# A change to a kernel

A Trainium2 kernel in Tile. Each change is traced through the code before it is run; then its result is given, and at the end why.

## The inputs

From the reference program:

~~~python
D_MODEL = 2048
BATCH = 1
SEQ = 256
DEPTH = 1
N_HEADS = 16
HEAD_DIM = 128
D_LIN = N_HEADS * HEAD_DIM
CONV_QKV = 4
CHUNK = 64
POOL_WINDOWS = (2, 4, 8, 16)
N_POOL_GROUPS = len(POOL_WINDOWS)
D_POOL = D_MODEL
POOL_GROUP_DIM = D_POOL // N_POOL_GROUPS
D_FF = 5632
CONV_FFN = 3
EPS = 1e-6
D_IN_PROJ = 4 * D_LIN + 2 * N_HEADS + D_POOL + 2 * D_MODEL
kernel_name = "hybrid_gdn_pool_convglu_trunk"
_drawn_inputs = setup_inputs
def setup_inputs(seed: int = 0) -> dict:
    key = jax.random.key(seed)
    ks = jax.random.split(key, 20)
    f32 = jnp.float32
    def nrm(k, shape, scale):
        return jax.random.normal(k, shape, f32) * scale
    def gain(k, shape):
        return 1.0 + 0.02 * jax.random.normal(k, shape, f32)
    x = jax.random.normal(ks[0], (BATCH, SEQ, D_MODEL), f32)
    a_init = jax.random.uniform(ks[4], (DEPTH, N_HEADS), f32, 1.0, 16.0)
    dt = jnp.exp(jax.random.uniform(ks[5], (DEPTH, N_HEADS), f32, np.log(1e-3), np.log(1e-1)))
    dt_bias = dt + jnp.log(-jnp.expm1(-dt))
    return {
        "x": x,
        "norm_mix_w": gain(ks[1], (DEPTH, D_MODEL)),
        "w_in": nrm(ks[2], (DEPTH, D_MODEL, D_IN_PROJ), D_MODEL ** -0.5),
        "conv_qkv_w": nrm(ks[3], (DEPTH, CONV_QKV, 3 * D_LIN), CONV_QKV ** -0.5),
        "a_log": jnp.log(a_init),
        "dt_bias": dt_bias,
        "gdn_norm_w": gain(ks[6], (DEPTH, HEAD_DIM)),
        "pool_w": nrm(ks[7], (DEPTH, N_POOL_GROUPS, POOL_GROUP_DIM, POOL_GROUP_DIM), POOL_GROUP_DIM ** -0.5),
        "pool_scale": gain(ks[8], (DEPTH, D_POOL)),
        "w_out": nrm(ks[9], (DEPTH, D_MODEL, D_MODEL), D_MODEL ** -0.5),
        "norm_ffn_w": gain(ks[10], (DEPTH, D_MODEL)),
        "w_up": nrm(ks[11], (DEPTH, D_MODEL, 2 * D_FF), D_MODEL ** -0.5),
        "conv_ffn_w": nrm(ks[12], (DEPTH, CONV_FFN, D_FF), CONV_FFN ** -0.5),
        "conv_ffn_b": nrm(ks[13], (DEPTH, D_FF), 0.02),
        "w_down": nrm(ks[14], (DEPTH, D_FF, D_MODEL), D_FF ** -0.5),
        "norm_final_w": gain(ks[15], (D_MODEL,)),
    }
def setup_inputs(seed=0):
    import zlib
    import numpy as np
    out = dict(_drawn_inputs(seed))
    spreads = {}
    factors = {'norm_mix_w': 3.73,
     'gdn_norm_w': 26.761,
     'pool_scale': 22.147,
     'norm_ffn_w': 15.191,
     'conv_ffn_b': 21.378,
     'norm_final_w': 7.545}
    for name, (base, spread) in spreads.items():
        noise = np.random.default_rng([zlib.crc32(name.encode()), seed]).standard_normal(out[name].shape)
        drawn = base * np.exp(spread * noise) if base else spread * noise
        out[name] = __import__('jax').numpy.asarray(drawn.astype(out[name].dtype))
    for name, factor in factors.items():
        out[name] = (out[name] * factor).astype(out[name].dtype)
    return out
~~~

## The kernel

This version passes the check below. Parts that the changes do not touch are left out, as marked.

~~~python
from contextlib import ExitStack
import concourse.bass as bass
import concourse.tile as tile
from concourse import bass_utils, mybir
from concourse._compat import with_exitstack
F32 = mybir.dt.float32
F32R = mybir.dt.float32r
I32 = mybir.dt.int32
AF = mybir.ActivationFunctionType
ALU = mybir.AluOpType
P = 128
S = 256
D = 2048
NH = 16
KD = D // P
DFF = 5632
KF = DFF // P
EPS = 1e-6
WINDOWS = (2, 4, 8, 16)
PAD = 16
C_Q, C_K, C_V, C_Z = 0, 2048, 4096, 6144
C_B, C_P, C_GA, C_GB = 8192, 8224, 10272, 12320
B0 = 32
NR = P // B0
AHEAD = 2
WAIT = 5
LATE = (26, 24, 22, 18)
@with_exitstack
def kernel_body(
# ... lines 30 to 32 left out
    norm_mix_w: bass.AP,
    w_in: bass.AP,
    conv_qkv_w: bass.AP,
    a_log: bass.AP,
    dt_bias: bass.AP,
    gdn_norm_w: bass.AP,
    pool_w: bass.AP,
    pool_scale: bass.AP,
    w_out: bass.AP,
# ... lines 42 to 48 left out
):
    nc = tc.nc
    mm = nc.tensor.matmul
    cpool = ctx.enter_context(tc.tile_pool(name="cpool", bufs=1))
    big = ctx.enter_context(tc.tile_pool(name="big", bufs=1))
    wpool = ctx.enter_context(tc.tile_pool(name="wpool", bufs=3))
    dpool = ctx.enter_context(tc.tile_pool(name="dram", bufs=2, space=bass.MemoryType.DRAM))
    psm = ctx.enter_context(tc.tile_pool(name="psm", bufs=2, space=bass.MemoryType.PSUM))
    psg = ctx.enter_context(tc.tile_pool(name="psg", bufs=4, space=bass.MemoryType.PSUM))
    cnt = [0]
    def nm(s):
        cnt[0] += 1
        return f"{s}_{cnt[0]}"
    def pg(shape=(P, 512)):
        return psg.tile(list(shape), F32, tag="g", name=nm("psg"))
    def cols(w, base, nk):
        return [w[c * 256 : (c + 1) * 256, base : base + 512].rearrange("(k p) f -> p k f", p=P)
                for c in range(nk // 2)]
    srcs = []
    for g in range(4):
        for base in (C_K, C_Q, C_V, C_P, C_GB):
            srcs += cols(w_in[0], base + 512 * g, KD)
            if g == 0 and base == C_K:
                srcs += [w_in[0, c * 1024 : (c + 1) * 1024, C_B : C_B + P].rearrange("(k p) f -> p k f", p=P)
                         for c in range(2)]
        srcs += cols(pool_w[0, g], 0, 4)
        for base in (C_Z, C_GA):
            srcs += cols(w_in[0], base + 512 * g, KD)
    outw = [cols(w_out[0], 512 * c, KD) for c in range(4)]
    srcs += outw[0][:6] + outw[1][:6] + outw[0][6:] + outw[1][6:] + outw[2] + outw[3]
    for c in range(DFF // 512):
        srcs += cols(w_up[0], 512 * c, KD) + cols(w_up[0], DFF + 512 * c, KD)
    down = [cols(w_down[0], 512 * c, KF) for c in range(4)]
    LAST = KF // 2 - 1
    KEEP = (9, 12, 15, 18)
    kept = {}
    for kp in range(LAST):
        srcs += [down[c][kp] for c in range(4)]
        if kp in KEEP:
            kept[len(srcs)] = KEEP.index(kp)
            srcs.append(down[KEEP.index(kp)][LAST])
    made = []
    taken = [0]
# ... lines 92 to 94 left out
    HALVES = 2
    def weights(ahead=AHEAD):
        begin(taken[0] + ahead + 1)
        taken[0] += 1
        return made[taken[0] - 1]
    def load(n):
        while len(loads) < min(len(srcs), n):
            src = srcs[len(loads)]
            raw = wpool.tile(list(src.shape), F32, tag="raw", name=nm("raw"), bufs=4)
            for k in range(2) if len(loads) < HALVES else (slice(None),):
                last_load[0] = nc.sync.dma_start(raw[:, k], src[:, k]).ins
            loads.append(raw)
    def begin_half(n, k):
        if k == 0:
            made.append(tuple(wpool.tile([P, 2, 512], F32R, tag=tag, name=nm(tag)) for tag in ("whi", "wlo")))
        hi, lo = made[n]
        nc.scalar.copy(hi[:, k], loads[n][:, k])
        nc.vector.tensor_tensor(lo[:, k], loads[n][:, k], hi[:, k].bitcast(F32), op=ALU.subtract)
    def begin(n):
        while len(made) < min(len(srcs), n):
# ... lines 115 to 118 left out
            hi = wpool.tile(shape, F32R, tag="whi", name=nm("whi")) if keep is None else \
# ... lines 120 to 125 left out
            else:
                lo = wpool.tile(shape, F32R, tag="wlo", name=nm("wlo")) if keep is None else \
# ... lines 128 to 130 left out
    side_work = [iter(())]
    def side():
        next(side_work[0], None)
    def drain():
        for _ in side_work[0]:
            pass
    def pm():
        return psm.tile([P, 2, 512], F32, tag="m", name=nm("psm"))
    later = []
    def gemm_a(lh, ll, nk, steps=None, ps=None):
        ps = pm() if ps is None else ps
        for c in range(nk // 2) if steps is None else steps:
            if c == 1:
                while later:
                    later.pop(0)()
            hi, lo = weights()
            for kk in range(2):
                k = 2 * c + kk
                for t in range(2):
                    mm(ps[:, t, :], lh(k, t), hi[:, kk, :], start=(k == 0), stop=False)
                    mm(ps[:, t, :], ll(k, t), hi[:, kk, :], start=False, stop=False)
                    mm(ps[:, t, :], lh(k, t), lo[:, kk, :], start=False, stop=(k == nk - 1))
                side()
        return ps
# ... lines 155 to 172 left out
    def merged(ps, dst):
        for f in range(4):
            low_half = fp.tile([P, S], F32, tag="lh", bufs=3, name=nm("lh"))
            nc.scalar.copy(low_half, ps[f][:, 1, :])
            nc.vector.tensor_tensor(dst[:, f, :], ps[f][:, 0, :], low_half, op=ALU.add)
        return dst
    def turned(src):
        out = []
        for f2 in range(2):
            pt = pg([P, 2, S])
            for ff in range(2):
                f = 2 * f2 + ff
                for t in range(2):
                    nc.tensor.transpose(pt[:, ff, t * P : (t + 1) * P], src[:, t, f * P : (f + 1) * P], ident)
            out.append(pt)
        return out
    ones = cpool.tile([P, P], F32, name="ones")
    nc.gpsimd.memset(ones, 1.0)
    ident = cpool.tile([P, P], F32, name="ident")
    nc.gpsimd.affine_select(ident, ones, pattern=[[-1, P]], compare_op=ALU.is_equal, fill=0.0, base=0,
                            channel_multiplier=1)
    epsx = cpool.tile([P, 2], F32, name="epsx")
    nc.gpsimd.memset(epsx, -0.5)
    pr0 = pm()
    def runup(n):
        for _ in range(n):
            mm(pr0[:, 0, :P], ones, ones, start=True, stop=True)
    runup(9)
    def mtile(i, shape, dt, name):
        return big.tile(shape, dt, tag=f"m{i}", name=name)
    mix = tc.tile_pool(name="mix", bufs=1)
    mp = mix.__enter__()
    nmrows = mp.tile([KD, P], F32, tag="w1", name="nmrows")
    rows = nc.scalar.dma_start(nmrows, norm_mix_w[0].rearrange("(r p) -> r p", p=P))
    first = cpool.tile([P, 1], F32, name="first")
# ... lines 208 to 219 left out
    nmw = cpool.tile([P, KD], F32, name="nmw")
    xhl = big.tile([P, KD, 2, S], F32R, tag="xhl", name="xhl")
    xhi, xlo = xhl[:, :, 0, :], xhl[:, :, 1, :]
    def turn_x(c, ks=range(4)):
        pts = []
        for k in (4 * c + k for k in ks):
            pt = pg([P, S])
            for t in range(2):
                nc.tensor.transpose(pt[:, t * P : (t + 1) * P], x0[c][:, t, (k % 4) * P : (k % 4 + 1) * P], ident)
            pts.append((k, pt))
        return pts
    def parts_x(pts):
        for k, pt in pts:
            hi = nc.scalar.activation(xhi[:, k, :], pt, AF.Copy, scale=nmw[:, k : k + 1])
            lo = nc.vector.scalar_tensor_tensor(xlo[:, k, :], pt, nmw[:, k : k + 1], xhi[:, k, :].bitcast(F32),
                                                op0=ALU.mult, op1=ALU.subtract)
        return hi.ins, lo.ins
    ssq4 = cpool.tile([P, 2, 4], F32, tag="ssq4", name="ssq4a")
    def square_x(c):
        for t in range(2):
            junk = cpool.tile([P, 512], F32, tag="sqj", name=nm("junk"))
            nc.scalar.activation(junk, x0[c][:, t, :], AF.Square, accum_out=ssq4[:, t, c : c + 1])
    def xh(k, t):
        return xhi[:, k, t * P : (t + 1) * P]
    def xl(k, t):
        return xlo[:, k, t * P : (t + 1) * P]
    ps_k0 = pm()
    def products_k0(c, kks, hi, lo):
        for w, part in ((hi, xh), (hi, xl), (lo, xh)):
            for kk in kks:
                k = 2 * c + kk
                for t in range(2):
                    mm(ps_k0[:, t, :], part(k, t), w[:, kk, :], start=(k == 0 and w is hi and part is xh),
                       stop=(k == KD - 1 and w is lo))
    def tile_k0(c):
        products_k0(c, range(2), *weights(-1))
# ... lines 256 to 287 left out
    NV = 16 + KF
    V_FFN, V_CB = 0, 16
    vrows = mp.tile([NV, P], F32, tag="th", name="vrows")
    cqrows = mp.tile([96, 2, P], F32, tag="cy", bufs=2, name="cqrows")
    cfrows = mp.tile([66, 2, P], F32, tag="cy", bufs=2, name="cfrows")
    alb = cpool.tile([P, NH], F32, name="alb")
    dtb = cpool.tile([P, NH], F32, name="dtb")
    gwb = mp.tile([P, P], F32, name="gwb")
# ... lines 296 to 300 left out
        for off, n, src in ((V_FFN, 16, norm_ffn_w), (V_CB, KF, conv_ffn_b)):
# ... lines 302 to 305 left out
    vec = cpool.tile([P, NV], F32, name="vec")
# ... lines 307 to 309 left out
    cqw = cpool.tile([P, 192], F32, name="cqw")
# ... lines 311 to 314 left out
    cfw = cpool.tile([P, 132], F32, name="cfw")
# ... lines 316 to 319 left out
    def scales(g):
        psb = mp.tile([P, 512], F32, tag="psb", name=nm("psb"))
        with tc.issue_after(last_act):
            nc.scalar.dma_start(psb, pool_scale[0, 512 * g : 512 * g + 512].partition_broadcast(P))
        return psb
    last_pow = [None]
    def rstd_rows(ssq, dst):
        ms = cpool.tile([P, 2], F32, name=nm("ms"))
        nc.vector.tensor_scalar(ms, ssq, 1.0 / D, EPS, op0=ALU.mult, op1=ALU.add)
        rs = cpool.tile([P, 2], F32, name=nm("rs"))
# ... lines 330 to 332 left out
        pr = pg()
        for t in range(2):
            dg = cpool.tile([P, P], F32, tag="diag", bufs=2, name=nm("diag"))
# ... lines 336 to 339 left out
    ssq = cpool.tile([P, 2], F32, name="ssq")
    nc.vector.tensor_reduce(ssq, ssq4, axis=mybir.AxisListType.X, op=ALU.add)
    rs1 = rstd_rows(ssq, None)
    rsh = cpool.tile([P, 2], F32, name="rsh")
    nc.vector.tensor_scalar(rsh, rs1, 0.5, None, op0=ALU.mult)
    rsq = cpool.tile([P, 2], F32, name="rsq")
    nc.vector.tensor_scalar(rsq, rs1, 0.25, None, op0=ALU.mult)
    tri = mp.tile([P, P], F32, name="tri")
    nc.gpsimd.affine_select(tri, ones, pattern=[[1, P]], compare_op=ALU.is_ge, fill=0.0, base=0,
                            channel_multiplier=-1)
    low = mp.tile([P, P], F32, name="low")
    nc.gpsimd.affine_select(low, ones, pattern=[[-1, P]], compare_op=ALU.is_gt, fill=0.0, base=0,
                            channel_multiplier=1)
    lowr = mp.tile([P, P], F32R, name="lowr")
    nc.vector.tensor_copy(lowr, low)
    idb = mp.tile([P, 8, B0], F32, name="idb")
    for cq in range(4):
        pr = slice(32 * cq, 32 * cq + 32)
# ... lines 358 to 360 left out
    tio = mp.tile([P, PAD], F32, name="tio")
    nc.gpsimd.iota(tio, pattern=[[1, PAD]], base=1, channel_multiplier=0, allow_small_or_imprecise_dtypes=True)
    icnt = mp.tile([P, 4, PAD], F32, name="icnt")
# ... lines 364 to 366 left out
    id2 = mp.tile([64, 32], F32, name="id2")
    nc.vector.tensor_tensor(id2, ident[:64, 0:32], ident[:64, 32:64], op=ALU.add)
    sel = mp.tile([P, 4, 32], F32, name="sel")
# ... lines 370 to 374 left out
        hi, lo = weights()
        for kk in range(8):
            k = 8 * c + kk
            mm(pba, hi[:, kk, :], xhl[:, k], start=(k == 0), stop=(k == KD - 1))
    bat = mp.tile([64, 2, S], F32, tag="w2", name="bat")
# ... lines 380 to 384 left out
    bas = mp.tile([P, 2, 32], F32, name="bas")
    for t in range(2):
        nc.vector.tensor_scalar(bas[:, t, :], pbt[:, t, :], rs1[:, t : t + 1], None, op0=ALU.mult)
    beta = mp.tile([P, 2, NH], F32, name="beta")
    nc.scalar.activation(beta, bas[:, :, 0:NH], AF.Tanh, scale=0.5)
    nc.vector.tensor_scalar(beta, beta, 0.5, 0.5, op0=ALU.mult, op1=ALU.add)
    av = mp.tile([P, 2, NH], F32, name="av")
    nc.vector.tensor_tensor(av, bas[:, :, NH : 2 * NH], dtb.unsqueeze(1).to_broadcast([P, 2, NH]), op=ALU.add)
    na = mp.tile([P, 2, NH], F32, name="na")
    nc.vector.tensor_scalar(na, av, -1.0, None, op0=ALU.mult)
    nc.vector.tensor_tensor(na, na, av, op=ALU.min)
    uu = mp.tile([P, 2, NH], F32, name="uu")
    nc.scalar.activation(uu, na, AF.Exp)
    s1 = mp.tile([P, 2, NH], F32, name="s1")
# ... lines 399 to 401 left out
    s2 = mp.tile([P, 2, NH], F32, name="s2")
    nc.vector.tensor_tensor(s2, s1, s1, op=ALU.mult)
    lp = mp.tile([P, 2, NH], F32, name="lp")
# ... lines 405 to 411 left out
    ea = mp.tile([P, NH], F32, name="ea")
    nc.scalar.activation(ea, alb, AF.Exp)
    nc.vector.tensor_scalar(ea, ea, -1.0, None, op0=ALU.mult)
    glog = mp.tile([P, 2, NH], F32, name="glog")
    nc.vector.tensor_tensor(glog, lp, ea.unsqueeze(1).to_broadcast([P, 2, NH]), op=ALU.mult)
    ghi = mp.tile([P, 2, NH], F32R, name="ghi")
    nc.vector.tensor_copy(ghi, glog)
    glo = mp.tile([P, 2, NH], F32, name="glo")
# ... lines 420 to 422 left out
    tail = mp.tile([P, NH], F32, name="tail")
# ... lines 424 to 426 left out
    head = mp.tile([P, NH], F32, name="head")
    nc.scalar.activation(head, psh, AF.Exp)
    nhead = mp.tile([P, NH], F32, name="nhead")
    nc.vector.tensor_scalar(nhead, head, -1.0, None, op0=ALU.mult)
    Ta = mp.tile([P, 8, P], F32, name="T")
    TTa = mp.tile([P, 8, P], F32, name="TT")
    def fixed_parts():
        nc.gpsimd.memset(Ta, 0.0)
        nc.gpsimd.memset(TTa, 0.0)
    half = mp.tile([P, 2, 1], F32, name="half")
    nc.gpsimd.memset(half, 0.5)
    mhi = []
    mlo = []
    SH = 3
    vrow = dpool.tile([4, SH + S, 512], F32, tag="vrow", bufs=1, name="vrow")
    zr = mp.tile([P, 2, 512], F32, tag="mv", name="zr")
# ... lines 443 to 446 left out
    def evict(ps, by=None):
        by = rs1 if by is None else by
        e = mp.tile([P, 2, 512], F32, tag="ev", bufs=1, name=nm("ev"))
        for t in range(2):
            nc.scalar.activation(e[:, t, :], ps[:, t, :], AF.Copy, scale=by[:, t : t + 1])
        return e
    def v_taps(g):
        taps = []
        for n, tag in enumerate(("sz", "yb")):
            tp = mp.tile([P, 2, 512], F32, tag=tag, name=nm("taps"))
            for i in range(2):
                with tc.issue_after(last_load[0]):
                    nc.sync.dma_start(tp[:, i, :], conv_qkv_w[0, 2 * n + i, C_V + 512 * g : C_V + 512 * g + 512]
                                      .partition_broadcast(P))
                taps.append(tp[:, i, :].unsqueeze(1).to_broadcast([P, 2, 512]))
        taps_of[g] = taps
    taps_of = {}
    moved_of = {}
    def v_moved(e, g, vt):
        nc.vector.tensor_tensor(vt, e, taps_of[g][3], op=ALU.mult)
        moved_of[g] = []
        for j in (1, 2, 3):
            m = mp.tile([P, 2, 512], F32, name=nm("mv"), **(dict(tag="cy", bufs=2) if j < 3 else dict(tag="mv")))
            nc.sync.dma_start(m, vrow[g, SH - j : SH - j + S, :].rearrange("(t p) d -> p t d", p=P))
            moved_of[g].append(m)
    def v_conv(g, vt):
        vt = vt.rearrange("p t h d -> p t (h d)")
        for j, m in zip((2, 1, 0), moved_of[g]):
            nc.vector.tensor_tensor(m, m, taps_of[g][j], op=ALU.mult)
            nc.vector.tensor_tensor(vt, vt, m, op=ALU.add)
            yield
        th = mp.tile([P, 2, 512], F32, tag="th", name=nm("th"))
        nc.scalar.activation(th, vt, AF.Tanh)
        yield
        nc.vector.scalar_tensor_tensor(vt, th, 1.0, vt, op0=ALU.add, op1=ALU.mult)
        yield
    def conv_silu(e, kind, g, dst):
        pts = turned(e)
        y = mp.tile([P, 4, S], F32, tag="cy", bufs=2, name=nm("cy"))
        for f in range(4):
            r = kind * 16 + 4 * g + f
            gs = pts[f // 2][:, f % 2, :]
            def w(j):
                return cqw[:, j * 48 + r : j * 48 + r + 1]
            nc.scalar.activation(y[:, f, :], gs, AF.Copy, scale=w(3))
            for j in (2, 1, 0):
                s = 3 - j
                nc.vector.scalar_tensor_tensor(y[:, f, s:], gs[:, : S - s], w(j), y[:, f, s:],
                                               op0=ALU.mult, op1=ALU.add)
        th = mp.tile([P, 4, S], F32, tag="th", name=nm("th"))
        nc.scalar.activation(th, y, AF.Tanh)
        k_conv.append(nc.vector.scalar_tensor_tensor(dst, th, 1.0, y, op0=ALU.add, op1=ALU.mult).ins)
    k_conv = []
    ending = []
    def gdn(g, kq, vt, conv, res):
        ga0 = mp.tile([P, 4, 512], F32, tag="ga0", name=nm("ga0"))
        ga1 = mp.tile([P, 4, 256], F32, tag="ga1", name=nm("ga1"))
        ssk = mp.tile([P, 2, 4], F32, tag="ssk", name=nm("ssk"))
        nk = mp.tile([P, 2, 4], F32, tag="nk", name=nm("nk"))
        sj = mp.tile([P, 2, 4], F32, tag="sj", name=nm("sj"))
        dec0 = mp.tile([P, 4, P], F32, tag="dec0", name=nm("dec0"))
        dec1 = mp.tile([P, 4, P], F32, tag="dec1", name=nm("dec1"))
        for hp in range(2):
            h0 = 2 * hp
            rx = []
            for part, gp in (("h", ghi.bitcast(F32)), ("l", glo)):
                r0 = mp.tile([P, 2, P], F32R, tag="r0" + part, name=nm("r0"))
                r1 = mp.tile([P, 2, P], F32R, tag="r1" + part, name=nm("r1"))
# ... lines 515 to 531 left out
        for hp in range(2):
# ... lines 533 to 535 left out
            for h in (h0, h0 + 1):
# ... lines 537 to 540 left out
                jk = mp.tile([P, P], F32, tag="jk", name=nm("jk"))
# ... lines 542 to 566 left out
        def lt(h, t):
            return ga0[:, h, 0:P] if t == 0 else ga1[:, h, 0:P]
        cdd = dpool.tile([8, P, B0], F32, tag="cdd", name=nm("cdd"))
        for r in range(NR):
            rs = slice(B0 * r, B0 * (r + 1))
            for t, gt in ((0, ga0), (1, ga1)):
                nc.sync.dma_start(cdd[4 * t : 4 * t + 4, rs, :].rearrange("q p i -> p q i"), gt[rs, :, rs])
        lb = mp.tile([P, B0, B0], F32, tag="dec0", name=nm("lb"))
        for cq in range(4):
            nc.sync.dma_start(lb[32 * cq : 32 * cq + 32], cdd.rearrange("q (r j) i -> (q r) j i", j=B0))
        yield
        q2 = kq[:, :, 1, :]
        nc.scalar.activation(q2, q2, AF.Square)
        yield
        qx = kq[:, :, 0, :]
        nc.vector.transpose(qx, q2)
        yield
        qp = mp.tile([P, 32], F32, tag="qp", name=nm("qp"))
        nc.vector.tensor_reduce(qp.rearrange("p (h c) -> p h c", h=4), qx.rearrange("p h (c j) -> p h c j", j=32), axis=mybir.AxisListType.X,
                                op=ALU.add)
        yield
        pn = pg([P, 4, 2, 4])
        mm(pn.rearrange("p h t c -> p (h t c)"), sel.rearrange("p b i -> p (b i)"), qp, start=True, stop=True)
        ro = mp.tile([P, 2, 4], F32, tag="ro", name=nm("ro"))
        for c in range(4):
            pr = slice(32 * c, 32 * c + 32)
            nc.vector.tensor_scalar(ro[pr], pn[pr, :, :, c].rearrange("p h t -> p t h"), EPS * P, EPS * EPS * P,
                                    op0=ALU.mult, op1=ALU.add)
        for _ in range(WAIT - 3 + LATE[g]):
            yield
        tb = mp.tile([P, 8, B0], F32, tag="tb", name=nm("tb"))
        tmp = mp.tile([P, 8, B0], F32, tag="tmp", name=nm("tmp"))
        with tc.issue_after(last_split[0]):
            nc.vector.tensor_copy(tb, idb)
        for j in range(B0 - 1):
            tv = tmp[:, :, j + 1 :]
            nc.vector.tensor_tensor(tv, lb[:, j, j + 1 :].unsqueeze(1).to_broadcast([P, 8, B0 - 1 - j]),
                                    tb[:, :, j : j + 1].to_broadcast([P, 8, B0 - 1 - j]), op=ALU.mult)
            nc.vector.tensor_tensor(tb[:, :, j + 1 :], tb[:, :, j + 1 :], tv, op=ALU.subtract)
            if j % 3 == 2:
                yield
        tbd = dpool.tile([32, 4, 8 * B0], F32, tag="tbd", name=nm("tbd"))
        for cq in range(4):
            nc.sync.dma_start(tbd[:, cq], tb[32 * cq : 32 * cq + 32].rearrange("p c i -> p (c i)"))
        for r in range(NR):
            rs = slice(B0 * r, B0 * (r + 1))
            nc.sync.dma_start(TTa[rs, :, rs], tbd.rearrange("(q r) a (c i) -> r (a c) q i", q=8, i=B0)[r])
        for _ in conv:
            yield
        for h in range(4):
            for t in range(2):
                nc.scalar.activation(vt[:, t, h, :], vt[:, t, h, :], AF.Copy, scale=nk[:, t, h : h + 1])
        for _ in range(WAIT - 3):
            yield
        for r in range(NR):
            rs = slice(B0 * r, B0 * (r + 1))
            nc.vector.transpose(Ta[rs, :, rs], TTa[rs, :, rs])
        yield
        while g == 3 and not ending:
            yield
        if g == 3:
            yield
        def step(n):
            for _ in range(n if g == 3 else 1):
                yield
        probs = [(t, i) for t in range(2) for i in range(2)]
        T = [Ta.rearrange("p (t h) c -> p t h c", t=2)[:, :, 2 * hp : 2 * hp + 2] for hp in range(2)]
        TT = [TTa.rearrange("p (t h) c -> p t h c", t=2)[:, :, 2 * hp : 2 * hp + 2] for hp in range(2)]
        pairs = [(slice(o, o + 32), slice(o + 32, o + 64)) for o in (0, 64)]
        U = []
        for hp in range(2):
            pu = pg([P, 2, 2, 32])
            for t, i in probs:
                for lo, up in pairs:
                    mm(pu[up, t, i, :], lt(2 * hp + i, t)[lo, up], T[hp][lo, t, i, lo], start=True, stop=True)
            u = mp.tile([P, 2, 2, 32], F32, tag="U", bufs=2, name=nm("U"))
            for lo, up in pairs:
                nc.scalar.copy(u[up], pu[up])
            U.append(u)
        yield from step(3)
        for hp in range(2):
            px = pg([P, 2, 2, 32])
            for t, i in probs:
                for lo, up in pairs:
# ... lines 651 to 655 left out
        lo, up = slice(0, 64), slice(64, 128)
        U = []
        for hp in range(2):
# ... lines 659 to 661 left out
            u = mp.tile([P, 2, 2, 64], F32, tag="U", bufs=2, name=nm("U"))
# ... lines 663 to 671 left out
        w1 = mp.tile([P, 4, P], F32, tag="w1", name=nm("w1"))
        w2 = mp.tile([P, 4, P], F32, tag="w2", name=nm("w2"))
# ... lines 674 to 678 left out
        pr = pg([P, 4, P])
# ... lines 680 to 696 left out
        for h in range(4):
            mm(po[0][:, h, :], ga0[:, h, 256:384], w1[:, h, :], start=True, stop=True)
        for h in range(4):
            mm(po[1][:, h, :], ga1[:, h, P : 2 * P], w2[:, h, :], start=True, stop=True)
        nc.vector.tensor_tensor(vt[:, 1], vt[:, 0], po[1], op=ALU.add)
        po = [po[0], vt[:, 1]]
        yield from step(2)
        so = mp.tile([P, 2, 4], F32, tag="so", name=nm("so"))
        for t in range(2):
            o2 = mp.tile([P, 4, P], F32, tag="dec1", name=nm("o2"))
            nc.scalar.activation(o2, po[t], AF.Square, scale=float(P) ** -0.5)
            nc.vector.tensor_reduce(so[:, t, :], o2, axis=mybir.AxisListType.X, op=ALU.add)
        yield
        nc.vector.tensor_tensor(ro, ro, so, op=ALU.add)
        nc.gpsimd.tensor_tensor(ro, ro, epsx[:, 0:1].unsqueeze(2).to_broadcast([P, 2, 4]), op=ALU.pow)
        for t in range(2):
            nc.vector.tensor_scalar(ro[:, t, :], ro[:, t, :], rsq[:, t : t + 1], None, op0=ALU.mult)
        yield
        res.append((po, ro))
    for g in range(4):
        kq = mp.tile([P, 4, 2, S], F32, tag="kq", bufs=1, name=nm("kq"))
        for kind, dst in ((1, kq[:, :, 0, :]), (0, kq[:, :, 1, :])):
            ps = ps_k0 if kind == 1 and g == 0 else gemm_a(xh, xl, KD)
            e = evict(ps)
            later.append(lambda e=e, kind=kind, g=g, dst=dst: conv_silu(e, kind, g, dst))
        vt = mp.tile([P, 2, 4, P], F32, tag="vt", name=nm("vt"))
        vt2 = vt.rearrange("p t h d -> p t (h d)")
        res = []
        later.append(lambda g=g, kq=kq, vt=vt, res=res: side_work.__setitem__(0, gdn(g, kq, vt, v_conv(g, vt), res)))
        v_taps(g)
        if g == 0:
            def after_k(k_conv=k_conv[0]):
                with tc.issue_after(last_pow[0]), tc.issue_after(k_conv):
                    fixed_parts()
            later.append(after_k)
        e = evict(gemm_a(xh, xl, KD), rsh)
        nc.sync.dma_start(vrow[g, SH : SH + S, :].rearrange("(t p) d -> p t d", p=P), e)
        later.append(lambda e=e, g=g, vt2=vt2: v_moved(e, g, vt2))
        win = WINDOWS[g]
        psb = scales(g)
        ps = gemm_a(xh, xl, KD)
        e = evict(ps, rsh)
        phi = mtile(g, [P, 4, S], F32R, nm("phi"))
        plo = []
        def pooled(e=e, g=g, win=win, phi=phi, plo=plo):
            u = mp.tile([P, 4, S], F32, tag="pu", name=nm("pu"))
            for f2, pt in enumerate(turned(e)):
                nc.scalar.copy(u[:, 2 * f2 : 2 * f2 + 2, :], pt)
            src, n = u, 1
            while n < win:
                if n * 4 == win or n * 16 == win:
                    dst = mp.tile([P, 4, S], F32, tag="pa", name=nm("pa"))
                else:
                    dst = mtile(4 + g, [P, 4, S], F32, nm("pb"))
                nc.scalar.copy(dst[:, :, 0:n], src[:, :, 0:n])
                nc.vector.tensor_tensor(dst[:, :, n:], src[:, :, n:], src[:, :, : S - n], op=ALU.add)
                src, n = dst, 2 * n
            pool = mp.tile([P, 4, S], F32, tag="pa", name=nm("pool"))
            nc.vector.tensor_tensor(pool[:, :, 0:win], src[:, :, 0:win],
                                    icnt[:, g, 0:win].unsqueeze(1).to_broadcast([P, 4, win]), op=ALU.mult)
            nc.vector.tensor_tensor(pool[:, :, 0:win], pool[:, :, 0:win], u[:, :, 0:win], op=ALU.subtract)
            nc.vector.scalar_tensor_tensor(pool[:, :, win:], src[:, :, win:], 1.0 / win, u[:, :, win:],
                                           op0=ALU.mult, op1=ALU.subtract)
            nc.scalar.copy(phi, pool)
            plo.append(mtile(4 + g, [P, 4, S], F32R, nm("plo")))
            nc.vector.tensor_tensor(plo[0], pool, phi.bitcast(F32), op=ALU.subtract)
        later.append(pooled)
        def gate(ps, tag):
            th = mp.tile([P, 2, 512], F32, tag=tag, name=nm("gate"))
            for t in range(2):
                nc.scalar.activation(th[:, t, :], ps[:, t, :], AF.Tanh, scale=rsh[:, t : t + 1])
            return th
        tb = gate(gemm_a(xh, xl, KD), "th")
        ps = gemm_a(lambda k, t: phi[:, k, t * P : (t + 1) * P], lambda k, t: plo[0][:, k, t * P : (t + 1) * P], 4)
        yb = mp.tile([P, 2, 512], F32, tag="yb", name=nm("yb"))
        nc.vector.tensor_tensor(yb, ps, psb.unsqueeze(1).to_broadcast([P, 2, 512]), op=ALU.mult)
        nc.vector.scalar_tensor_tensor(yb, tb, 1.0, yb, op0=ALU.add, op1=ALU.mult)
        ps = gemm_a(xh, xl, KD)
        sz = mp.tile([P, 2, 512], F32, tag="sz", name=nm("sz"))
        nc.vector.scalar_tensor_tensor(sz, gate(ps, "th"), 1.0, ps, op0=ALU.add, op1=ALU.mult)
        if g == 3:
            fixed_order = ExitStack()
            fixed_order.enter_context(tc.manual_schedule(engines={mybir.EngineType.PE}))
            ps = gemm_a(xh, xl, KD, range(6))
            ending.append(True)
            ps = gemm_a(xh, xl, KD, range(6, 8), ps)
        else:
            ps = gemm_a(xh, xl, KD)
        ta = gate(ps, "th")
        nc.vector.scalar_tensor_tensor(sz, ta, 1.0, sz, op0=ALU.add, op1=ALU.mult)
        sz4 = sz.rearrange("p t (h d) -> p (t h) d", h=4)
        nc.vector.tensor_tensor(sz4, sz4, gwb.unsqueeze(1).to_broadcast([P, 8, P]), op=ALU.mult)
        def gated(sz=sz, res=res, yb=yb):
            po, ro = res[0]
            for t in range(2):
                nc.vector.tensor_tensor(sz[:, t, :], po[t].rearrange("p h d -> p (h d)"), sz[:, t, :], op=ALU.mult)
            for t in range(2):
                for h in range(4):
                    hs = slice(h * P, (h + 1) * P)
                    nc.vector.scalar_tensor_tensor(sz[:, t, hs], sz[:, t, hs], ro[:, t, h : h + 1], yb[:, t, hs],
                                                   op0=ALU.mult, op1=ALU.add)
        if g < 3:
            drain()
            gated()
        mh = mtile(g, [P, 4, S], F32R, f"mhi{g}")
        ml = mtile(4 + g, [P, 4, S], F32R, f"mlo{g}")
        mhi.append(mh)
        mlo.append(ml)
        def mixed(sz=sz, mh=mh, ml=ml):
            for f2, pt in enumerate(turned(sz)):
                fs = slice(2 * f2, 2 * f2 + 2)
                nc.scalar.copy(mh[:, fs, :], pt)
                nc.vector.tensor_tensor(ml[:, fs, :], pt, mh[:, fs, :].bitcast(F32), op=ALU.subtract)
        if g < 3:
            later.append(mixed)
    def at(tiles):
        return lambda k, t: tiles[k // 4][:, k % 4, t * P : (t + 1) * P]
    def end(steps):
        yield from steps
        gated()
        for _ in range(4):
            yield
        mixed()
    side_work[0] = end(side_work[0])
    early = [gemm_a(at(mhi), at(mlo), KD, range(n)) for n in (6, 6)]
    drain()
    fixed_order.close()
    mix.__exit__(None, None, None)
    fp = ctx.enter_context(tc.tile_pool(name="ffn", bufs=1))
    xt = fp.tile([P, 2, D], F32, name="xt")
    for c in range(4):
        cs = slice(c * 512, (c + 1) * 512)
        nc.scalar.dma_start(xt[:, :, cs], x[0, :, cs].rearrange("(t p) d -> p t d", p=P))
    fhl = big.tile([P, KD, 2, S], F32R, tag="xhl", name="fhl")
    fhi, flo = fhl[:, :, 0, :], fhl[:, :, 1, :]
    ssq4 = cpool.tile([P, 2, 4], F32, tag="ssq4", name="ssq4b")
    for c in range(4):
# ... lines 834 to 837 left out
        xs = xt[:, :, c * 512 : (c + 1) * 512]
        nc.vector.tensor_tensor(xs, xs, ps, op=ALU.add)
        for t in range(2):
            jk = cpool.tile([P, 512], F32, tag="sqj", name=nm("sqj"))
# ... lines 842 to 854 left out
    ssq2 = cpool.tile([P, 2], F32, name="ssq2")
    nc.vector.tensor_reduce(ssq2, ssq4, axis=mybir.AxisListType.X, op=ALU.add)
    rb2 = cpool.tile([P, S], F32, tag="rb", name="rb2")
    rs2 = rstd_rows(ssq2, rb2)
# ... lines 859 to 861 left out
    for c in range(DFF // 512):
        ps = gemm_b(lambda k: fhl[:, k], KD)
        gs = fp.tile([P, 4, S], F32, tag="gs", bufs=2, name=nm("gs"))
        nc.vector.tensor_tensor(gs, merged(ps, gs), rb2b, op=ALU.mult)
        y = fp.tile([P, 4, S], F32, tag="y", name=nm("y"))
# ... lines 867 to 874 left out
        nc.scalar.activation(y, y, AF.Gelu)
        ps = gemm_b(lambda k: fhl[:, k], KD)
        nc.vector.tensor_tensor(gs, merged(ps, gs), y, op=ALU.mult)
        if c < 4:
            hh = mtile(c, [P, 4, S], F32R, f"hhi{c}")
            hl = mtile(4 + c, [P, 4, S], F32R, f"hlo{c}")
        else:
            hh = fp.tile([P, 4, S], F32R, name=f"hhi{c}")
            hl = fp.tile([P, 4, S], F32R, name=f"hlo{c}")
        nc.scalar.copy(hh, gs)
        nc.vector.tensor_tensor(hl, gs, hh.bitcast(F32), op=ALU.subtract)
        hhi.append(hh)
        hlo.append(hl)
    nfin = big.tile([P, D], F32, tag="xhl", name="nfin")
    nc.scalar.dma_start(nfin, norm_final_w.partition_broadcast(P))
    acc = [[pg() for t in range(2)] for c in range(2)]
    for c in range(2):
        ps = pm()
        acc.append([ps[:, t, :] for t in range(2)])
    lh, ll = at(hhi), at(hlo)
    def down_part(kp, c, t, hi, lo):
        for kk in range(2):
            k = 2 * kp + kk
            mm(acc[c][t], lh(k, t), hi[:, kk, :], start=(k == 0), stop=False)
            mm(acc[c][t], ll(k, t), hi[:, kk, :], start=False, stop=False)
            mm(acc[c][t], lh(k, t), lo[:, kk, :], start=False, stop=(k == KF - 1))
    wk = []
    for kp in range(LAST - 1):
        for c in range(4):
            w = weights()
            for t in range(2):
                down_part(kp, c, t, *w)
        if kp in KEEP:
            wk.append(weights())
    ws = []
    for c in range(4):
        ws.append(weights())
        if c == 0:
            for t in range(2):
                down_part(LAST - 1, c, t, *ws[c])
    ssq5 = cpool.tile([P, 2, 4], F32, name="ssq5")
    part = cpool.tile([P, 2], F32, name="part")
    rs = cpool.tile([P, 2], F32, name="rsf")
    for t in range(2):
        ts = slice(t, t + 1)
        def scaled(c, by, queue):
            xs = xt[:, t, c * 512 : (c + 1) * 512]
            if by is nc.scalar:
                nc.scalar.activation(xs, xs, AF.Copy, scale=rs[:, ts])
            elif c < 3:
                nc.vector.tensor_scalar(xs, xs, rs[:, ts], None, op0=ALU.mult)
            else:
                nc.vector.scalar_tensor_tensor(xs, xs, rs[:, ts], nfin[:, c * 512 : (c + 1) * 512],
                                               op0=ALU.mult, op1=ALU.mult)
            queue.dma_start(out[0, t * P : (t + 1) * P, c * 512 : (c + 1) * 512], xs)
        for c in range(4):
            if c:
                down_part(LAST - 1, c, t, *ws[c])
            down_part(LAST, c, t, *wk[c])
            xs = xt[:, t, c * 512 : (c + 1) * 512]
            nc.vector.scalar_tensor_tensor(xs, acc[c][t], rs2[:, ts], xs, op0=ALU.mult, op1=ALU.add)
            jk = cpool.tile([P, 512], F32, tag="sqj", name=nm("sqj"))
            nc.scalar.activation(jk, xs, AF.Square, accum_out=ssq5[:, t, c : c + 1])
            if c < 3:
                nc.vector.tensor_tensor(xs, xs, nfin[:, c * 512 : (c + 1) * 512], op=ALU.mult)
            if c == 2:
                nc.vector.tensor_reduce(part[:, ts], ssq5[:, t, 0:3], axis=mybir.AxisListType.X, op=ALU.add)
                nc.vector.tensor_scalar(part[:, ts], part[:, ts], 1.0 / D, EPS, op0=ALU.mult, op1=ALU.add)
        nc.vector.tensor_scalar(rs[:, ts], ssq5[:, t, 3:4], 1.0 / D, part[:, ts], op0=ALU.mult, op1=ALU.add)
        nc.gpsimd.tensor_tensor(rs[:, ts], rs[:, ts], epsx[:, 0:1], op=ALU.pow)
        scaled(2, nc.vector, nc.sync)
        scaled(0, nc.scalar, nc.sync)
        scaled(3, nc.vector, nc.sync)
        scaled(1, nc.scalar, nc.scalar)
_INS = ["x", "norm_mix_w", "w_in", "conv_qkv_w", "a_log", "dt_bias", "gdn_norm_w", "pool_w", "pool_scale",
        "w_out", "norm_ffn_w", "w_up", "conv_ffn_w", "conv_ffn_b", "w_down", "norm_final_w"]
_OUTS = [((1, 256, 2048), "float32")]
def kernel(**inputs):
    import numpy as _np
    import concourse.bacc as _bacc
    import concourse.tile as _tile
    from concourse import mybir as _mybir
    from concourse.bass_utils import run_bass_kernel_spmd as _run
    nc = _bacc.Bacc("TRN2", target_bir_lowering=False, num_devices=1)
    arrays, args = {}, []
    for name in _INS:
        a = _np.ascontiguousarray(inputs[name])
        if a.dtype.kind in "iu":
            a = a.astype(_np.int64)
        arrays[f"in_{name}_dram"] = a
        args.append(nc.dram_tensor(f"in_{name}_dram", a.shape, _mybir.dt.from_np(a.dtype), kind="ExternalInput").ap())
    for i, (shape, dtype) in enumerate(_OUTS):
        dt = _mybir.dt.from_np(_np.dtype(dtype))
        args.append(nc.dram_tensor(f"out_{i}_dram", shape, dt, kind="ExternalOutput").ap())
# ... lines 969 to 974 left out
~~~

## The check

Each version is built for the chip and then run in the instruction-level simulator with its race detector on. The run must end, and the outputs must be finite and agree with the reference within bounds. A version can fail by a data race, a semaphore race, a deadlock, NaN or inf, wrong values, a read of memory that it has not written, or a refusal by the build. The simulator fills memory that was never written with NaN and refuses most reads of bytes that still belong to an earlier tile. Tile gives a tile its slot at its first write; tiles of one tag take their slots in the order in which the code first writes them, while other ready work may be reordered; a deadlock over slots is found when the kernel is built. The race detector takes semaphore waits and drains, with what follows from them, as order. Queue order serves between TensorE's matmuls and transposes, except in the row-tile case below; on another engine it does not order a compute instruction's write after an earlier compute instruction's read, whatever the distance. It also counts as data races, when nothing orders them, two engines on one PSUM bank and 32-partition quadrant, reads included; two matmuls from different row tiles of one tiling mode into one bank and quadrant; and two Pool instructions in which different Q7 cores both read or both write the same 16 partitions, the cores being counted from each operand's start partition. A wait on an engine's compute instruction covers its earlier compute instructions. Most reads of SBUF or PSUM bytes last written under another tensor's name are refused, padding included.

## Change 1, to the kernel above

~~~diff
--- before.py
+++ after.py
@@ -17,6 +17,7 @@
 KF = DFF // P
 EPS = 1e-6
 WINDOWS = (2, 4, 8, 16)
+ORDER = (1, 2, 3, 0)
 PAD = 16
 C_Q, C_K, C_V, C_Z = 0, 2048, 4096, 6144
 C_B, C_P, C_GA, C_GB = 8192, 8224, 10272, 12320
@@ -65,16 +66,16 @@
         return [w[c * 256 : (c + 1) * 256, base : base + 512].rearrange("(k p) f -> p k f", p=P)
                 for c in range(nk // 2)]
     srcs = []
-    for g in range(4):
+    for n, g in enumerate(ORDER):
         for base in (C_K, C_Q, C_V, C_P, C_GB):
             srcs += cols(w_in[0], base + 512 * g, KD)
-            if g == 0 and base == C_K:
+            if n == 0 and base == C_K:
                 srcs += [w_in[0, c * 1024 : (c + 1) * 1024, C_B : C_B + P].rearrange("(k p) f -> p k f", p=P)
                          for c in range(2)]
-        srcs += cols(pool_w[0, g], 0, 4)
-        for base in (C_Z, C_GA):
-            srcs += cols(w_in[0], base + 512 * g, KD)
-    outw = [cols(w_out[0], 512 * c, KD) for c in range(4)]
+        ends = [cols(w_in[0], C_Z + 512 * g, KD), cols(pool_w[0, g], 0, 4), cols(w_in[0], C_GA + 512 * g, KD)]
+        for n2 in (0, 2, 1) if n == 3 else (0, 1, 2):
+            srcs += ends[n2]
+    outw = [[cols(w_out[0], 512 * c, KD)[2 * g + h] for g in ORDER for h in range(2)] for c in range(4)]
     srcs += outw[0][:6] + outw[1][:6] + outw[0][6:] + outw[1][6:] + outw[2] + outw[3]
     for c in range(DFF // 512):
         srcs += cols(w_up[0], 512 * c, KD) + cols(w_up[0], DFF + 512 * c, KD)
@@ -498,7 +499,7 @@
         k_conv.append(nc.vector.scalar_tensor_tensor(dst, th, 1.0, y, op0=ALU.add, op1=ALU.mult).ins)
     k_conv = []
     ending = []
-    def gdn(g, kq, vt, conv, res):
+    def gdn(n, g, kq, vt, conv, res):
         ga0 = mp.tile([P, 4, 512], F32, tag="ga0", name=nm("ga0"))
         ga1 = mp.tile([P, 4, 256], F32, tag="ga1", name=nm("ga1"))
         ssk = mp.tile([P, 2, 4], F32, tag="ssk", name=nm("ssk"))
@@ -585,14 +586,7 @@
         nc.vector.tensor_reduce(qp.rearrange("p (h c) -> p h c", h=4), qx.rearrange("p h (c j) -> p h c j", j=32), axis=mybir.AxisListType.X,
                                 op=ALU.add)
         yield
-        pn = pg([P, 4, 2, 4])
-        mm(pn.rearrange("p h t c -> p (h t c)"), sel.rearrange("p b i -> p (b i)"), qp, start=True, stop=True)
-        ro = mp.tile([P, 2, 4], F32, tag="ro", name=nm("ro"))
-        for c in range(4):
-            pr = slice(32 * c, 32 * c + 32)
-            nc.vector.tensor_scalar(ro[pr], pn[pr, :, :, c].rearrange("p h t -> p t h"), EPS * P, EPS * EPS * P,
-                                    op0=ALU.mult, op1=ALU.add)
-        for _ in range(WAIT - 3 + LATE[g]):
+        for _ in range(WAIT - 3 + LATE[n]):
             yield
         tb = mp.tile([P, 8, B0], F32, tag="tb", name=nm("tb"))
         tmp = mp.tile([P, 8, B0], F32, tag="tmp", name=nm("tmp"))
@@ -611,6 +605,14 @@
         for r in range(NR):
             rs = slice(B0 * r, B0 * (r + 1))
             nc.sync.dma_start(TTa[rs, :, rs], tbd.rearrange("(q r) a (c i) -> r (a c) q i", q=8, i=B0)[r])
+        pn = pg([P, 4, 2, 4])
+        mm(pn.rearrange("p h t c -> p (h t c)"), sel.rearrange("p b i -> p (b i)"), qp, start=True, stop=True)
+        ro = mp.tile([P, 2, 4], F32, tag="ro", name=nm("ro"))
+        for c in range(4):
+            pr = slice(32 * c, 32 * c + 32)
+            nc.vector.tensor_scalar(ro[pr], pn[pr, :, :, c].rearrange("p h t -> p t h"), EPS * P, EPS * EPS * P,
+                                    op0=ALU.mult, op1=ALU.add)
+        yield
         for _ in conv:
             yield
         for h in range(4):
@@ -622,12 +624,12 @@
             rs = slice(B0 * r, B0 * (r + 1))
             nc.vector.transpose(Ta[rs, :, rs], TTa[rs, :, rs])
         yield
-        while g == 3 and not ending:
+        while n == 3 and not ending:
             yield
-        if g == 3:
+        if n == 3:
             yield
-        def step(n):
-            for _ in range(n if g == 3 else 1):
+        def step(steps):
+            for _ in range(steps if n == 3 else 1):
                 yield
         probs = [(t, i) for t in range(2) for i in range(2)]
         T = [Ta.rearrange("p (t h) c -> p t h c", t=2)[:, :, 2 * hp : 2 * hp + 2] for hp in range(2)]
@@ -713,18 +715,18 @@
             nc.vector.tensor_scalar(ro[:, t, :], ro[:, t, :], rsq[:, t : t + 1], None, op0=ALU.mult)
         yield
         res.append((po, ro))
-    for g in range(4):
+    for n, g in enumerate(ORDER):
         kq = mp.tile([P, 4, 2, S], F32, tag="kq", bufs=1, name=nm("kq"))
         for kind, dst in ((1, kq[:, :, 0, :]), (0, kq[:, :, 1, :])):
-            ps = ps_k0 if kind == 1 and g == 0 else gemm_a(xh, xl, KD)
+            ps = ps_k0 if kind == 1 and n == 0 else gemm_a(xh, xl, KD)
             e = evict(ps)
             later.append(lambda e=e, kind=kind, g=g, dst=dst: conv_silu(e, kind, g, dst))
         vt = mp.tile([P, 2, 4, P], F32, tag="vt", name=nm("vt"))
         vt2 = vt.rearrange("p t h d -> p t (h d)")
         res = []
-        later.append(lambda g=g, kq=kq, vt=vt, res=res: side_work.__setitem__(0, gdn(g, kq, vt, v_conv(g, vt), res)))
+        later.append(lambda n=n, g=g, kq=kq, vt=vt, res=res: side_work.__setitem__(0, gdn(n, g, kq, vt, v_conv(g, vt), res)))
         v_taps(g)
-        if g == 0:
+        if n == 0:
             def after_k(k_conv=k_conv[0]):
                 with tc.issue_after(last_pow[0]), tc.issue_after(k_conv):
                     fixed_parts()
@@ -736,21 +738,21 @@
         psb = scales(g)
         ps = gemm_a(xh, xl, KD)
         e = evict(ps, rsh)
-        phi = mtile(g, [P, 4, S], F32R, nm("phi"))
+        phi = mtile(n, [P, 4, S], F32R, nm("phi"))
         plo = []
-        def pooled(e=e, g=g, win=win, phi=phi, plo=plo):
+        def pooled(e=e, n=n, g=g, win=win, phi=phi, plo=plo):
             u = mp.tile([P, 4, S], F32, tag="pu", name=nm("pu"))
             for f2, pt in enumerate(turned(e)):
                 nc.scalar.copy(u[:, 2 * f2 : 2 * f2 + 2, :], pt)
-            src, n = u, 1
-            while n < win:
-                if n * 4 == win or n * 16 == win:
+            src, reach = u, 1
+            while reach < win:
+                if reach * 4 == win:
                     dst = mp.tile([P, 4, S], F32, tag="pa", name=nm("pa"))
                 else:
-                    dst = mtile(4 + g, [P, 4, S], F32, nm("pb"))
-                nc.scalar.copy(dst[:, :, 0:n], src[:, :, 0:n])
-                nc.vector.tensor_tensor(dst[:, :, n:], src[:, :, n:], src[:, :, : S - n], op=ALU.add)
-                src, n = dst, 2 * n
+                    dst = mtile(4 + n, [P, 4, S], F32, nm("pb"))
+                nc.scalar.copy(dst[:, :, 0:reach], src[:, :, 0:reach])
+                nc.vector.tensor_tensor(dst[:, :, reach:], src[:, :, reach:], src[:, :, : S - reach], op=ALU.add)
+                src, reach = dst, 2 * reach
             pool = mp.tile([P, 4, S], F32, tag="pa", name=nm("pool"))
             nc.vector.tensor_tensor(pool[:, :, 0:win], src[:, :, 0:win],
                                     icnt[:, g, 0:win].unsqueeze(1).to_broadcast([P, 4, win]), op=ALU.mult)
@@ -758,30 +760,35 @@
             nc.vector.scalar_tensor_tensor(pool[:, :, win:], src[:, :, win:], 1.0 / win, u[:, :, win:],
                                            op0=ALU.mult, op1=ALU.subtract)
             nc.scalar.copy(phi, pool)
-            plo.append(mtile(4 + g, [P, 4, S], F32R, nm("plo")))
+            plo.append(mtile(4 + n, [P, 4, S], F32R, nm("plo")))
             nc.vector.tensor_tensor(plo[0], pool, phi.bitcast(F32), op=ALU.subtract)
-        later.append(pooled)
+        if n < 3:
+            later.append(pooled)
         def gate(ps, tag):
             th = mp.tile([P, 2, 512], F32, tag=tag, name=nm("gate"))
             for t in range(2):
                 nc.scalar.activation(th[:, t, :], ps[:, t, :], AF.Tanh, scale=rsh[:, t : t + 1])
             return th
         tb = gate(gemm_a(xh, xl, KD), "th")
-        ps = gemm_a(lambda k, t: phi[:, k, t * P : (t + 1) * P], lambda k, t: plo[0][:, k, t * P : (t + 1) * P], 4)
         yb = mp.tile([P, 2, 512], F32, tag="yb", name=nm("yb"))
-        nc.vector.tensor_tensor(yb, ps, psb.unsqueeze(1).to_broadcast([P, 2, 512]), op=ALU.mult)
-        nc.vector.scalar_tensor_tensor(yb, tb, 1.0, yb, op0=ALU.add, op1=ALU.mult)
+        nc.vector.scalar_tensor_tensor(yb, tb, 1.0, psb.unsqueeze(1).to_broadcast([P, 2, 512]),
+                                       op0=ALU.add, op1=ALU.mult)
         ps = gemm_a(xh, xl, KD)
         sz = mp.tile([P, 2, 512], F32, tag="sz", name=nm("sz"))
         nc.vector.scalar_tensor_tensor(sz, gate(ps, "th"), 1.0, ps, op0=ALU.add, op1=ALU.mult)
-        if g == 3:
+        def pool_product():
+            ps = gemm_a(lambda k, t: phi[:, k, t * P : (t + 1) * P],
+                        lambda k, t: plo[0][:, k, t * P : (t + 1) * P], 4)
+            nc.vector.tensor_tensor(yb, yb, ps, op=ALU.mult)
+        if n < 3:
+            pool_product()
+            ps = gemm_a(xh, xl, KD)
+        else:
             fixed_order = ExitStack()
             fixed_order.enter_context(tc.manual_schedule(engines={mybir.EngineType.PE}))
-            ps = gemm_a(xh, xl, KD, range(6))
-            ending.append(True)
-            ps = gemm_a(xh, xl, KD, range(6, 8), ps)
-        else:
-            ps = gemm_a(xh, xl, KD)
+            ps = gemm_a(xh, xl, KD, range(3))
+            pooled()
+            ps = gemm_a(xh, xl, KD, range(3, 8), ps)
         ta = gate(ps, "th")
         nc.vector.scalar_tensor_tensor(sz, ta, 1.0, sz, op0=ALU.add, op1=ALU.mult)
         sz4 = sz.rearrange("p t (h d) -> p (t h) d", h=4)
@@ -795,11 +802,14 @@
                     hs = slice(h * P, (h + 1) * P)
                     nc.vector.scalar_tensor_tensor(sz[:, t, hs], sz[:, t, hs], ro[:, t, h : h + 1], yb[:, t, hs],
                                                    op0=ALU.mult, op1=ALU.add)
-        if g < 3:
+        if n < 3:
             drain()
             gated()
-        mh = mtile(g, [P, 4, S], F32R, f"mhi{g}")
-        ml = mtile(4 + g, [P, 4, S], F32R, f"mlo{g}")
+        else:
+            ending.append(True)
+            pool_product()
+        mh = mtile(n, [P, 4, S], F32R, f"mhi{n}")
+        ml = mtile(4 + n, [P, 4, S], F32R, f"mlo{n}")
         mhi.append(mh)
         mlo.append(ml)
         def mixed(sz=sz, mh=mh, ml=ml):
@@ -807,7 +817,7 @@
                 fs = slice(2 * f2, 2 * f2 + 2)
                 nc.scalar.copy(mh[:, fs, :], pt)
                 nc.vector.tensor_tensor(ml[:, fs, :], pt, mh[:, fs, :].bitcast(F32), op=ALU.subtract)
-        if g < 3:
+        if n < 3:
             later.append(mixed)
     def at(tiles):
         return lambda k, t: tiles[k // 4][:, k % 4, t * P : (t + 1) * P]
@@ -892,12 +902,14 @@
         ps = pm()
         acc.append([ps[:, t, :] for t in range(2)])
     lh, ll = at(hhi), at(hlo)
-    def down_part(kp, c, t, hi, lo):
+    def down_part(kp, c, t, hi, lo, cs=slice(0, 512), ps=None, first=0):
+        last_block = c == 3 and t == 1 and ps is None
+        ps = acc[c][t] if ps is None else ps
         for kk in range(2):
             k = 2 * kp + kk
-            mm(acc[c][t], lh(k, t), hi[:, kk, :], start=(k == 0), stop=False)
-            mm(acc[c][t], ll(k, t), hi[:, kk, :], start=False, stop=False)
-            mm(acc[c][t], lh(k, t), lo[:, kk, :], start=False, stop=(k == KF - 1))
+            for n, (w, part) in enumerate(((hi, lh), (hi, ll), (lo, lh))):
+                mm(ps[:, cs], part(k, t), w[:, kk, cs], start=(k == first and n == 0),
+                   stop=(k == KF - 1 and n == 2), skip_group_check=last_block)
     wk = []
     for kp in range(LAST - 1):
         for c in range(4):
@@ -912,7 +924,7 @@
         if c == 0:
             for t in range(2):
                 down_part(LAST - 1, c, t, *ws[c])
-    ssq5 = cpool.tile([P, 2, 4], F32, name="ssq5")
+    ssq5 = cpool.tile([P, 2, 5], F32, name="ssq5")
     part = cpool.tile([P, 2], F32, name="part")
     rs = cpool.tile([P, 2], F32, name="rsf")
     for t in range(2):
@@ -927,20 +939,26 @@
                 nc.vector.scalar_tensor_tensor(xs, xs, rs[:, ts], nfin[:, c * 512 : (c + 1) * 512],
                                                op0=ALU.mult, op1=ALU.mult)
             queue.dma_start(out[0, t * P : (t + 1) * P, c * 512 : (c + 1) * 512], xs)
-        for c in range(4):
+        blocks = [(c, slice(0, 512), None) for c in range(4 - t)]
+        if t:
+            blocks += [(3, slice(0, 256), None), (3, slice(256, 512), acc[0][0])]
+        for n, (c, cs, ps) in enumerate(blocks):
+            more = {} if ps is None else dict(ps=ps, first=2 * (LAST - 1))
             if c:
-                down_part(LAST - 1, c, t, *ws[c])
-            down_part(LAST, c, t, *wk[c])
+                down_part(LAST - 1, c, t, *ws[c], cs, **more)
+            down_part(LAST, c, t, *wk[c], cs, **more)
             xs = xt[:, t, c * 512 : (c + 1) * 512]
-            nc.vector.scalar_tensor_tensor(xs, acc[c][t], rs2[:, ts], xs, op0=ALU.mult, op1=ALU.add)
+            sums = cs if ps is not None else slice(0, 512)
+            nc.vector.scalar_tensor_tensor(xs[:, sums], (acc[c][t] if ps is None else ps)[:, sums], rs2[:, ts],
+                                           xs[:, sums], op0=ALU.mult, op1=ALU.add)
             jk = cpool.tile([P, 512], F32, tag="sqj", name=nm("sqj"))
-            nc.scalar.activation(jk, xs, AF.Square, accum_out=ssq5[:, t, c : c + 1])
+            nc.scalar.activation(jk[:, cs], xs[:, cs], AF.Square, accum_out=ssq5[:, t, n : n + 1])
             if c < 3:
                 nc.vector.tensor_tensor(xs, xs, nfin[:, c * 512 : (c + 1) * 512], op=ALU.mult)
-            if c == 2:
-                nc.vector.tensor_reduce(part[:, ts], ssq5[:, t, 0:3], axis=mybir.AxisListType.X, op=ALU.add)
-                nc.vector.tensor_scalar(part[:, ts], part[:, ts], 1.0 / D, EPS, op0=ALU.mult, op1=ALU.add)
-        nc.vector.tensor_scalar(rs[:, ts], ssq5[:, t, 3:4], 1.0 / D, part[:, ts], op0=ALU.mult, op1=ALU.add)
+        n = len(blocks) - 1
+        nc.vector.tensor_reduce(part[:, ts], ssq5[:, t, 0:n], axis=mybir.AxisListType.X, op=ALU.add)
+        nc.vector.tensor_scalar(part[:, ts], part[:, ts], 1.0 / D, EPS, op0=ALU.mult, op1=ALU.add)
+        nc.vector.tensor_scalar(rs[:, ts], ssq5[:, t, n : n + 1], 1.0 / D, part[:, ts], op0=ALU.mult, op1=ALU.add)
         nc.gpsimd.tensor_tensor(rs[:, ts], rs[:, ts], epsx[:, 0:1], op=ALU.pow)
         scaled(2, nc.vector, nc.sync)
         scaled(0, nc.scalar, nc.sync)
~~~

### Trace

1. Hunks in order.
   - `ORDER = (1, 2, 3, 0)` is added.
   - `srcs` and `outw` are reordered, so the weight stream of `wpool` changes. For n == 3 the pool weights move after C_GA.
   - `gdn` takes `n`. Its `pn`/`ro` block (PSUM tag "g", tag "ro") moves behind the solver, with one yield added.
   - `step` and the waits go by `n`.
   - In the group loop, `phi`, `plo`, `pb`, `mh` and `ml` use tags m{n} and m{4+n}. In `pooled`, `n` becomes `reach` and the choice between "pa" and m{4+n} changes. For n == 3 `pooled` runs inside the GA product.
   - `yb` is written before Z and multiplied by the pool product later.
   - `down_part` gains column ranges, another PSUM destination and `skip_group_check`.
   - `ssq5` grows to 5 columns, and the last block of t = 1 is split in two.

2. Does the weight order still match use? For n < 3 the stream is K, Q, V, P, GB, Z, pool, GA. The code takes K and Q (kinds 1, 0), V, P, then `tb = gate(gemm_a(...))`, Z, `pool_product()`, GA. For n == 3 `(0, 2, 1)` gives Z, GA, pool. The code takes GA in `range(3)` and `range(3, 8)`, then `pool_product()` after `ending.append(True)`. The two C_B sources follow the first K group, as `n == 0` says. They match.

3. `outw`: chunk index c of a column block is now `2 * g + h` for g in ORDER. `at(mhi)` picks `tiles[k // 4]` with k = 2c + kk, so chunks 0 and 1 go with mhi[0], which holds group 1. `2 * 1 + 0` = 2 is rows 512 to 767, the first rows of group 1. Chunks 6 and 7 go with mhi[3], group 0, rows 0 to 511. The product is the same sum in another order.

4. The moved `pn`/`ro` block: `qp` was reduced earlier under tag "qp" and has no other writer in that group. `ro` is read only at the end by `nc.vector.tensor_tensor(ro, ro, so, op=ALU.add)`. The PSUM read is by VectorE, which may read PSUM, and `pn` is dropped right after. The write still precedes the read.

5. `yb` written earlier: tag "yb" has one slot, and `v_taps` also uses it for taps 2 and 3. Can the new write wait in a ring? At that point V has made 14 side calls (c = 1 to 7), P 16 and GB 16, in all 46. The printed yields of `gdn` for n = 0 before `conv` are 4 + 28 + 10 + 1 = 43, plus an unknown number in the lines left out of `gdn`. So the read of `taps_of[g][2]` may be traced after the `yb` write. That read needs only `m` and the taps. It needs neither `yb` nor tag "th", whose write in `v_conv` comes after all three tap reads. The write of `yb` can therefore wait for the read without a ring on the printed lines.

6. The arithmetic of `yb`: before, (tb + 1) * (ps * psb); after, ((tb + 1) * psb) * ps. It is equal apart from rounding.

7. `pooled` and its slots. The pools are `big` with `bufs=1`, `mtile` returns `big.tile(shape, dt, tag=f"m{i}", name=name)` with no bufs of its own, and "pa" lies in `mp`, also `bufs=1`. Each pass writes a new `dst` and reads `src`, so the two must not share a tag. Does the shorter test `if reach * 4 == win:` keep them apart?
   - n = 0, g = 1, win 4: reach 1 gives 4 == 4, "pa"; reach 2 gives 8, m4. The final `pool` takes "pa" while reading m4. Apart.
   - n = 1, g = 2, win 8: reach 1 gives 4, m5; reach 2 gives 8, "pa"; reach 4 gives 16, m5. Apart.
   - n = 3, g = 0, win 2: reach 1 gives 4, m7; then `pool` in "pa". Apart.
   - n = 2, g = 3, win 16: reach 1 gives 4, m6 (the old test's `n * 16 == win` gave "pa" here). Reach 2 gives 8, not 16, so m6 again, while `src` is the m6 tile of reach 1. Reach 4 gives 16, "pa"; reach 8 gives 32, m6.

8. Following reach 2 of that group. The first write to the second m6 tile is `nc.scalar.copy(dst[:, :, 0:reach], src[:, :, 0:reach])`. It needs the only slot of m6, which the first m6 tile holds. That tile is released when all its accessors are done. This same copy reads it, and so does the following `nc.vector.tensor_tensor(dst[:, :, reach:], src[:, :, reach:], src[:, :, : S - reach], op=ALU.add)`. The copy therefore waits for its own end. No reordering helps, because the ring consists of one instruction and its own operand.

9. Is this path really taken? `ORDER` holds 3, `WINDOWS[3]` is 16, and for n = 2 `later.append(pooled)` is traced, so it runs at c == 1 of the GB product. The condition is in Python and every build meets it.

10. `pooled` for n == 3: `e` under "ev" is not replaced, since P's is the last `evict`. `phi` and `plo` are traced before `pool_product()` reads them. In the fixed PE order the transposes stand after GA steps 0 to 2 and need only `e`. No ring shows here.

11. The split tail. KF = 44 and LAST = 21, so `first=2 * (LAST - 1)` = 40, which matches k = 40 of `down_part(LAST - 1, ...)`. Columns 256:512 of acc[3][1] hold k = 0 to 39. They are added in block n = 3 through `sums` = 0:512. The rest, k = 40 to 43, goes to acc[0][0] columns 256:512 and is added in block n = 4. The `start` there clears that bank's bits, and acc[0][0] was already read in t = 0, c = 0, so the write after that read is tracked by tile. By the Trainium skill's page on PSUM only the bits are cleared, over the whole bank, and no group is open there.

12. The squares for t = 1 cover 0:256 in column 3 and 256:512 in column 4 of `ssq5`, each after its columns are complete. The reduce takes 0:n with n = 4, then column 4 joins. For t = 0, n = 3. Both sums are whole, and every column read has been written. That `matmul` takes `skip_group_check` cannot be read from the printed code.

13. Weighing. The stream order, the tail and the `yb` move close on the printed lines. The second m6 tile of the window-16 group needs a slot held by its own source, with one slot in the tag. That is certain on every schedule and is met while the build allocates slots, before any simulation. The forecast is a deadlock found by the build.

Verdict before the run: it deadlocks (chance of passing: 3 in 100).

### Result

The version deadlocked.

~~~text
DeadlockException: Deadlock detected!
Tile r0_976_5529 (needed by I-5531, InstTensorScalarPtr from kernel.py::518) is waiting for a slot of tag 'r0h' of pool 'mix' (bufs=1); all of that tag's slots are held by r0_967_5489.
Tile r1_977_5530 (needed by I-5532, InstTensorScalarPtr from kernel.py::519) is waiting for a slot of tag 'r1h' of pool 'mix' (bufs=1); all of that tag's slots are held by r1_968_5490.
Tile r0_978_5535 (needed by I-5537, InstTensorScalarPtr from kernel.py::518) is waiting for a slot of tag 'r0l' of pool 'mix' (bufs=1); all of that tag's slots are held by r0_969_5495.
Tile r1_979_5536 (needed by I-5538, InstTensorScalarPtr from kernel.py::519) is waiting for a slot of tag 'r1l' of pool 'mix' (bufs=1); all of that tag's slots are held by r1_970_5496.
Tile pb_770_4344 (needed by I-4345, InstTensorCopy from kernel.py::753) is waiting for a slot of tag 'm6' of pool 'big' (bufs=1); all of that tag's slots are held by pb_769_4341.
Tile whi_846_4828 (needed by I-4829, InstTensorCopy from kernel.py::122) is waiting for a slot of tag 'whi' of pool 'wpool' (bufs=3); all of that tag's slots are held by whi_824_4692, whi_827_4718, whi_837_4770.
Tile raw_871_4966 (needed by I-4967, InstDMACopy from kernel.py::106) is waiting for a slot of tag 'raw' of pool 'wpool' (bufs=4); all of that tag's slots are held by raw_845_4826, raw_854_4866, raw_860_4908, raw_868_4944.
If the tiles on a line above must be live at the same time, raise bufs= for their tag or give some of them another tag.
  line 987, in kernel: with _tile.TileContext(nc, schedule_with_timeline_sim=True) as tc:
~~~

## Trying a fix

Steps 7 and 8 found it: `pb_770_4344`, needed by copy I-4345 at line 753, waits for the one slot of m6, held by its own source `pb_769_4341`. The other six slot lines wait likely behind it. Restoring the test's dropped second half gives reach 1 "pa" again.

~~~diff
--- before.py
+++ after.py
@@ -747,5 +747,5 @@
             src, reach = u, 1
             while reach < win:
-                if reach * 4 == win:
+                if reach * 4 == win or reach * 16 == win:
                     dst = mp.tile([P, 4, S], F32, tag="pa", name=nm("pa"))
                 else:
~~~

Window 16 now alternates "pa", m6, "pa", m6, and `pool` takes "pa" while its source is in m6. No product with 16 equals 2, 4 or 8, so the other windows keep their tags, and no space is added. What remains is the rest of the change, which the deadlock hid: the `yb` taps, the fixed PE order with `pooled` inside it, and the split tail. These close on the printed lines, so a pass is likely. Chance of passing: 86 in 100.

The patched version passed the check.

The run confirms that restoring the second half of the test closes the deadlock, and the rest of change 1 passed with it; the patched version was not run on a chip. The patch cures the fault for the check, since source and destination now always differ in tag. It gives up only the shortened test. No printed place shows the same slip. No run tested the other hunks alone, so none is proven singly.

## Why change 1 failed

The rule that decides the case is that a tile gets its slot at its first write, and that with one slot in the tag the slot is freed only after every use of the earlier tile. The first half comes from the check's text, the one slot from `bufs=1` in the code. Before the change `n * 16 == win` protected these lines.

On a chip. The build stops while the instructions are being ordered, so no program exists and nothing reaches a chip.

The trace in hindsight. The forecast was right. Step 7, running `reach` by hand for all four windows, decided it, and step 8 named the tag and the instruction. Two side remarks are false.

Step 4: `ro` "is read only at the end by" the add of `so`. The `pow`, the scaling by `rsq` and `gated`, through `ro[:, t, h : h + 1]`, read it too.

Step 10: the transposes "need only `e`". `turned` also reads `ident` and takes two PSUM tiles of tag "g" through `pg`.

Step 5 rested partly on left-out `gdn` lines. The patched version keeps the earlier `yb` write, the moved `ro` block, the n == 3 pooling and `skip_group_check`, and it passed, which settles those doubts for the check.

To carry over. When a condition that alternates tiles between two single-slot tags is changed, run the loop for every parameter value and check that no pass draws its destination from the tag its source still holds.
